# A change to a kernel

A Trainium2 kernel in raw Bass. Each change is traced through the code before it is run; then its result is given, and at the end why.

## The inputs

From the reference program:

~~~python
D_MODEL = 1024
BATCH = 1
SEQ = 1024
DEPTH = 2
DEC_BATCH = 8
DEC_SEQ = 1
PAST_LEN = 256
PAGE_SIZE = 128
N_MIXERS = 2
N_A_LAYERS = (DEPTH + 1) // 2
N_B_LAYERS = DEPTH // 2
WINDOWS = (128, 512, 2048)
DILATIONS = (1, 4, 16)
N_GROUPS = 3
A_HEADS = 8
A_HEAD_DIM = 64
A_BLOCK = 128
R_HEADS = 4
R_QK_DIM = D_MODEL // R_HEADS
R_V_DIM = 2 * R_QK_DIM
R_CHUNK = 128
FFN_HIDDEN = ((8 * D_MODEL + 3 * 256 - 1) // (3 * 256)) * 256
ROPE_THETA = 10000.0
EPS = 1e-6
kernel_name = "dilated_window_retention_hybrid_step"
_drawn_inputs = setup_inputs
def setup_inputs(seed: int = 0) -> dict:
    key = jax.random.key(seed)
    ks = jax.random.split(key, 24)
    f32 = jnp.float32
    def nrm(k, shape, scale):
        return scale * jax.random.normal(k, shape, f32)
    a_width = A_HEADS * A_HEAD_DIM
    r_in = R_HEADS * (2 * R_QK_DIM + 2 * R_V_DIM)
    return {
        "x_prompt": nrm(ks[0], (BATCH, SEQ, D_MODEL), 1.0),
        "x_sample": nrm(ks[1], (DEC_BATCH, DEC_SEQ, D_MODEL), 1.0),
        "cache_kv_g0": nrm(ks[2], (N_A_LAYERS, DEC_BATCH, min(WINDOWS[0], PAST_LEN), 2, A_HEADS, A_HEAD_DIM), 1.0),
        "cache_kv_g1": nrm(ks[3], (N_A_LAYERS, DEC_BATCH, min(WINDOWS[1], PAST_LEN), 2, A_HEADS, A_HEAD_DIM), 1.0),
        "cache_kv_g2": nrm(ks[4], (N_A_LAYERS, DEC_BATCH, min(WINDOWS[2], PAST_LEN), 2, A_HEADS, A_HEAD_DIM), 1.0),
        "state_retention": nrm(ks[5], (N_B_LAYERS, DEC_BATCH, R_HEADS, R_QK_DIM, R_V_DIM), 1.0),
        "mix_norm": 1.0 + nrm(ks[6], (DEPTH, D_MODEL), 0.1),
        "ffn_norm": 1.0 + nrm(ks[7], (DEPTH, D_MODEL), 0.1),
        "a_w_qkv": nrm(ks[8], (N_A_LAYERS, D_MODEL, N_GROUPS * 3 * a_width), D_MODEL ** -0.5),
        "a_q_norm": 1.0 + nrm(ks[9], (N_A_LAYERS, N_GROUPS, A_HEAD_DIM), 0.1),
        "a_k_norm": 1.0 + nrm(ks[10], (N_A_LAYERS, N_GROUPS, A_HEAD_DIM), 0.1),
        "a_w_o": nrm(ks[11], (N_A_LAYERS, a_width, D_MODEL), a_width ** -0.5),
        "r_w_in": nrm(ks[12], (N_B_LAYERS, D_MODEL, r_in), D_MODEL ** -0.5),
        "r_out_norm": 1.0 + nrm(ks[13], (N_B_LAYERS, R_HEADS, R_V_DIM), 0.1),
        "r_w_o": nrm(ks[14], (N_B_LAYERS, R_HEADS * R_V_DIM, D_MODEL), (R_HEADS * R_V_DIM) ** -0.5),
        "f_w_gate": nrm(ks[15], (DEPTH, D_MODEL, FFN_HIDDEN), D_MODEL ** -0.5),
        "f_w_up": nrm(ks[16], (DEPTH, D_MODEL, FFN_HIDDEN), D_MODEL ** -0.5),
        "f_w_down": nrm(ks[17], (DEPTH, FFN_HIDDEN, D_MODEL), FFN_HIDDEN ** -0.5),
    }
def setup_inputs(seed=0):
    import zlib
    import numpy as np
    out = dict(_drawn_inputs(seed))
    spreads = {}
    factors = {'a_q_norm': 2.956}
    for name, (base, spread) in spreads.items():
        noise = np.random.default_rng([zlib.crc32(name.encode()), seed]).standard_normal(out[name].shape)
        drawn = base * np.exp(spread * noise) if base else spread * noise
        out[name] = __import__('jax').numpy.asarray(drawn.astype(out[name].dtype))
    for name, factor in factors.items():
        out[name] = (out[name] * factor).astype(out[name].dtype)
    return out
~~~

## The kernel

This version passes the check below. Parts that the changes do not touch are left out, as marked.

~~~python
from contextlib import ExitStack
import concourse.bass as bass
from concourse import mybir
F32 = mybir.dt.float32
F32R = mybir.dt.float32r
ALU = mybir.AluOpType
ACT = mybir.ActivationFunctionType
AX = mybir.AxisListType
P = 128
D = 1024
KC = D // P
NS, NP = 8, 1024
T = NS + NP
# ... lines 14 to 18 left out
G, H, DH = 3, 8, 64
AW = H * DH
# ... lines 21 to 25 left out
SLOTS = 3
CS = 3
RS = 4
# ... lines 29 to 54 left out
C_ORDER = (2, 3, 4, 5, 6, 7, 0, 1)
# ... lines 56 to 75 left out
def trunk(nc, x, w, c, kv_cache, state_in, y, kv_p, kv_s, ret_p, ret_s, scratch):
    qkv_dram, acc_dram, q_dram, k_dram, v_dram, g_dram = scratch
    ctx = ExitStack()
    def sb(name, shape, dt=F32, scope=None):
        return (scope or ctx).enter_context(nc.sbuf_tensor(name, shape, dt))
# ... lines 81 to 119 left out
    B = ExitStack()
# ... lines 121 to 123 left out
    B = ExitStack()
    rw = sb("rw", [P, RW, 2 * TS], scope=B)
    un = sb("un", [P, 4, TS], scope=B)
    xs2 = sb("xs2", [P, KC, NS], scope=B)
    B.close()
# ... lines 129 to 134 left out
    A = ExitStack()
    hH = sb("hH", [P, KC, T], F32R, A)
    hL = sb("hL", [P, KC, T], F32R, A)
    B = ExitStack()
    xs0 = sb("xs0", [P, KC, NS], scope=B)
    B.close()
# ... lines 141 to 144 left out
    A = ExitStack()
    bS = sb("bS", [P, 2, NS, H], scope=A)
    bl = sb("bl", [NS * H, 4], scope=A)
    B = ExitStack()
    bK = sb("bK", [P, 2, 2, AW], scope=B)
    bQ = sb("bQ", [P, 2, 2, AW], scope=B)
# ... lines 151 to 153 left out
    qkv = sb("qkv", [P, QS, 3, AW], scope=B2)
    aq = sb("aq", [P, 4, P], scope=B2)
    ak = sb("ak", [P, 2, 4, P], scope=B2)
    sc = sb("sc", [P, 2, H, 2 * P], scope=B2)
    pt = sb("pt", [P, H, 2, P], scope=B2)
    al = sb("al", [P, 2, H, DH + 2], scope=B2)
    B2.close()
    B2 = ExitStack()
    cb = sb("cb", [P, CS, G, H, DH + 2], scope=B2)
    cw = sb("cw", [P, 2, G, H], scope=B2)
    cm = sb("cm", [P, 4, H], scope=B2)
    cp = sb("cp", [P, AW], scope=B2)
    bV = sb("bV", [P, NS, 2, AW], scope=B2)
    B2.close()
    B.close()
    B = ExitStack()
# ... lines 170 to 178 stand in the diff
    kd = sb("kd", [P, 2, 2, P], scope=A)
    qd = sb("qd", [P, 2, 2, P], scope=A)
    sT = sb("sT", [P, 2, P], scope=A)
    state = sb("state", [P, 2, RV], scope=A)
    rsq = sb("rsq", [P, 4, P], scope=A)
    rr = sb("rr", [P, 2, P], scope=A)
# ... lines 185 to 195 left out
    head_tables = sb("head_tables", [P, 2 * P + 1 + 2 * NP // P], scope=A)
# ... lines 197 to 204 left out
    decay = head_tables[:, 2 * P:2 * P + 1 + 2 * NP // P]
    g1 = decay[:, 0:1]
    kdec = [decay[:, 1 + ch:2 + ch] for ch in range(NP // P)]
    grow = [decay[:, 9 + ch:10 + ch] for ch in range(NP // P)]
    top.close()
    ps = ctx.enter_context(nc.psum_tensor("ps", [P, 8, 512], F32))
# ... lines 211 to 218 left out
    table_loaded = sem("table_loaded")
# ... lines 220 to 238 left out
    cb_loaded = [sem(f"cb_loaded{b}") for b in range(CS)]
    c_max, c_step, cm_done, cw_exp, co_ready, co_turned, o_hi, o_lo = (sem(n) for n in ("c_max", "c_step", "cm_done", "cw_exp", "co_ready", "co_turned", "o_hi", "o_lo"))
# ... lines 241 to 243 left out
    b_scored, b_turned, b_step, b_exp, b_pturned, b_masked, b_pv, b_diag, b_out = (
        sem(n) for n in ("b_scored", "b_turned", "b_step", "b_exp", "b_pturned", "b_masked", "b_pv",
# ... lines 246 to 281 left out
    with nc.Block() as block:
        @block.gpsimd
        def _(pool):
# ... lines 285 to 304 left out
            for u in range(3, U_WO + SLOTS):
                pp, part = (u - SLOTS) // 2, (u - SLOTS) % 2
# ... lines 307 to 349 left out
        def _(sp):
# ... lines 351 to 357 left out
            for r, m in enumerate(M_ORDER):
                if r >= 3:
                    sp.wait_ge(row_sum, r - 2)
                for part in ([slice(32 * j, 32 * j + 32) for j in range(4)] if m == 0 else [slice(0, P)]):
                    rows = slice(0, 32) if m == 0 else slice(tile_columns(m), tile_columns(m) + P)
                    sp.dma_start(xr[part, r % 3, :], c["x_rows"][rows, :]).then_inc(xr_loaded[r % 3], 16)
# ... lines 364 to 378 left out
            sp.wait_ge(rope_done, G * 2 * MT)
            sp.dma_start(maskP[:, :], c["maskP"]).then_inc(table_loaded, 16)
            sp.dma_start(maskD[:, :], c["maskD"]).then_inc(table_loaded, 16)
            def pieces(src, a):
                g, i = a // 8, a % 8
                if g == 0:
                    return [(slice(0, P), src[i * P:(i + 1) * P, :])]
                if g == 1:
                    return [(slice(0, P), src.rearrange("(l r) n -> r l n", r=4)[i // 2, i % 2 * P:(i % 2 + 1) * P, :])]
                by_residue = src.rearrange("(l r) n -> r l n", r=16)
                return [(slice(q * 64, (q + 1) * 64), by_residue[2 * i + q, :, :]) for q in range(2)]
            def at_load(a, tensors, loaded):
                for s in tensors:
                    for part, src in pieces(qkv_dram[a // 8, s, NS:T, :], a):
                        sp.dma_start(qkv[part, a % QS, s, :], src).then_inc(loaded[a % QS], 16)
            def cache_rows(b, s):
                cols = slice(s * AW, (s + 1) * AW)
                return ((slice(0, P), 0, kv_cache[0][b, :, cols]),
                        (slice(0, 64), 1, kv_cache[1][b, :, cols].rearrange("(l r) n -> l r n", r=4)[:, 0, :]),
                        (slice(64, 80), 1, kv_cache[2][b, :, cols].rearrange("(l r) n -> l r n", r=16)[:, 0, :]),
                        (slice(80, 83), 1, qkv_dram[:, 1 + s, b, :]))
            def sample_load(b):
                if b >= 2:
                    sp.wait_ge(b_scored, b - 1)
                for part, tl, src in cache_rows(b, 0):
                    sp.dma_start(bK[part, b % 2, tl, :], src).then_inc(b_loaded[b % 2], 16)
                for part, tl, g in ((slice(0, P), 0, 0), (slice(0, 64), 1, 1), (slice(64, 80), 1, 2)):
                    n = part.stop - part.start
                    sp.dma_start(bQ[part, b % 2, tl, :], qkv_dram[g, 0, b, :].partition_broadcast(n)).then_inc(b_loaded[b % 2], 16)
                sp.dma_start(bQ[80:83, b % 2, 1, :], qkv_dram[:, 0, b, :]).then_inc(b_loaded[b % 2], 16)
            for b in range(QB):
                sp.wait_ge(stored[b], 16 * (stores_to((G - 1) * 3 * MT, b) + 1))
# ... lines 411 to 417 left out
            for a in range(AU):
                sp.wait_ge(acc_ready, a + 1)
                for part, dst in pieces(acc_dram[a // 8], a):
                    sp.dma_start(dst, al[part, a % 2, :, :].rearrange("p h n -> p (h n)")).then_inc(acc_stored[a % 2], 16)
                if 1 <= a and a + QS - 1 < AU:
                    at_load(a + QS - 1, (2,), av_loaded)
                if a + QS < AU:
                    at_load(a + QS, (0, 1), aqk_loaded)
                if 2 <= a + 1 < NS:
                    sample_load(a + 1)
                if a == NS + 2:
# ... lines 429 to 435 stand in the diff
                if m >= CS:
                    sp.wait_ge(co_ready, m - CS + 1)
                rows = slice(C_ORDER[m] * P, (C_ORDER[m] + 1) * P)
                sp.dma_start(cb[:, m % CS, :, :, :].rearrange("p g h n -> p g (h n)"),
                             acc_dram[:, rows, :].rearrange("g p n -> p g n")).then_inc(cb_loaded[m % CS], 16)
                if m >= 1:
                    for b in (range(2) if m == 1 else range(m, m + 1)):
                        for part, tl, src in cache_rows(b, 1):
                            sp.dma_start(bV[part, b, tl, :], src).then_inc(bv_loaded[b // 2], 16)
            for g in range(G):
                sp.dma_start(kv_s[g][:, 0:kv_s[g].shape[1] - 1, :], kv_cache[g][:, 1:, :]).then_inc(copied, 16)
            for g in range(G):
                n = kv_p[g].shape[0]
                for s in range(2):
                    sp.dma_start(kv_p[g][:, s, :], qkv_dram[g, 1 + s, T - n:T, :]).then_inc(copied, 16)
                    sp.dma_start(kv_s[g][:, kv_s[g].shape[1] - 1, s * AW:(s + 1) * AW], qkv_dram[g, 1 + s, 0:NS, :]).then_inc(copied, 16)
            sp.wait_ge(job_done, J_FFN0)
            sp.dma_start(cosR[:, :], c["cosR"]).then_inc(table_loaded, 16)
            sp.dma_start(sinR[:, :], c["sinR"]).then_inc(table_loaded, 16)
            sp.dma_start(ron[:, :, :], c["ron"]).then_inc(table_loaded, 16)
# ... lines 456 to 561 left out
        def _(act):
# ... lines 563 to 579 left out
            def root(n, x):
                act.wait_ge(sum_done, sum_index(n, x) + 1)
                act.activation(rt[:, T_ORDER[x], :], ps[:, sum_bank(n, x), 0:TS], ACT.Sqrt, bias=epsb, scale=1.0 / D).then_inc(root_ready, 1)
# ... lines 583 to 593 left out
            for n in range(TILES):
# ... lines 595 to 603 left out
                if pp % 3 < 2:
# ... lines 605 to 614 left out
                    if pp % 3 == 0:
                        act.activation(rq[:, k, 0:heads], ss[:, k, 0:heads], ACT.Sqrt, bias=tokn[:, 1, m:m + 1], scale=1.0).then_inc(root_q, 1)
                    else:
                        act.activation(rq[:, k, 0:heads], ss[:, k, 0:heads], ACT.Sqrt, bias=tokn[:, 0, m:m + 1], scale=1.0 / DH).then_inc(root_q, 1)
                    qk_tiles += 1
                else:
# ... lines 621 to 623 left out
                    act.activation(ot[:, n % QB, 0:heads * DH], ps[:, b, 0:heads * DH], ACT.Copy, scale=tokn[:, 2, m:m + 1]).then_inc(drained[b], 1)
                if n == MT - 1:
                    act.activation(tokn[:, 3, :], tokn[:, 0, :], ACT.Sqrt, scale=1.0 / EPS).then_inc(tok_root, 1)
            for b in range(QB):
                act.wait_ge(stored[b], 16 * (stores_to(TILES, b) + 1))
            for b in range(NB):
                act.sem_inc(drained[b], G * QKV_J // NB - len(range(b, TILES, NB)))
            def queries(f):
# ... lines 632 to 634 left out
                act.activation(aq[:, :, :], ps[:, 0, :].rearrange("p (c t) -> p c t", c=4), ACT.Copy).then_inc(aq_ready, 1)
            def exps(f, xs):
                for x in xs:
                    w_ = sc[:, f % 2, x, (0 if AT_PREV[f] else P):2 * P]
                    act.activation(w_, w_, ACT.Exp, bias=al[:, f % 2, x, DH:DH + 1],
                                   accum_out=al[:, f % 2, x, DH + 1:DH + 2]).then_inc(p_ready, 1)
            def turned_odd(a, n):
# ... lines 642 to 644 left out
                if AT_PREV[a]:
                    act.activation(pt[:, 2 * q:2 * q + 2, :, :], src, ACT.Copy).then_inc(pt_ready2, 1)
                else:
                    act.activation(pt[:, 2 * q:2 * q + 2, 1, :], src[:, :, 1, :], ACT.Copy).then_inc(pt_ready2, 1)
            act.wait_ge(table_loaded, 32)
            def exps_half(a, half):
                act.wait_ge(m_ready, 2 * a + half + 1)
                exps(a, EXP_ORDER[4 * half:4 * half + 4])
# ... lines 653 to 658 left out
                turned_odd(a, 3)
                if a + 2 < AU:
                    queries(a + 2)
                if a + 1 < AU:
                    exps_half(a + 1, 0)
                    exps_half(a + 1, 1)
# ... lines 665 to 673 stand in the diff
                    act.activation(oH[:, :, cols], ps[:, 6, :].rearrange("p (c t) -> p c t", c=4), ACT.Copy).then_inc(o_hi, 1)
            act.wait_ge(co_turned, NP // P)
            cols = slice(NS + C_ORDER[-1] * P, NS + (C_ORDER[-1] + 1) * P)
            act.activation(oH[:, :, cols], ps[:, 6, :].rearrange("p (c t) -> p c t", c=4), ACT.Copy).then_inc(o_hi, 1)
            act.wait_ge(b_out, 1)
            act.activation(oH[:, :, 0:NS], ps[:, 7, 0:4 * NS].rearrange("p (c t) -> p c t", c=4), ACT.Copy).then_inc(o_hi, 1)
# ... lines 680 to 706 left out
            def r1_head(h, first):
# ... lines 708 to 710 left out
                if first:
# ... lines 712 to 714 left out
                    act.activation(tokn[:, 3, :], ps[:, 6, 0:2 * MT].rearrange("p (m a) -> p m a", a=2)[:, :, 0], ACT.Sqrt, bias=epsb,
                                   scale=1.0 / D).then_inc(tok_root, 1)
# ... lines 717 to 730 left out
                for u in range(2):
                    unit_cut(4 + u)
                    for q in range(6):
# ... lines 734 to 736 left out
                        if first and u == 0 and q == 0:
                            act.wait_ge(table_loaded, 16 * 8)
                        act.wait_ge(silu_done, h * 12 + (u * 6 + q + 1))
                        act.activation(rw[:, n % RW, 0:TS], rw[:, n % RW, 0:TS], ACT.Copy,
                                       scale=ron[:, h, 2 * u + q % 2:2 * u + q % 2 + 1]).then_inc(gate_ready, 1)
# ... lines 742 to 744 left out
            def ro_head(h, last):
                act.wait_ge(head_loaded, h * 48 + 48)
                def y_cut(ch):
                    act.wait_ge(y_ready, h * 8 + (ch + 1))
                    act.activation(yH[:, :, NS + ch * P:NS + (ch + 1) * P], ry[:, ch % 2, :, :], ACT.Copy).then_inc(y_hi, 1)
                def z_scale(b):
                    act.wait_ge(z_loaded[b % RS], h * (32 * NS // RS) + 32 * (b // RS + 1))
                    act.activation(zS[:, b % RS, :, :], zS[:, b % RS, :, :], ACT.Copy, scale=g1).then_inc(z_scaled, 1)
                def y_root(ch):
                    act.wait_ge(rsum_done, h * 8 + (ch + 1))
                    act.activation(rr[:, ch % 2, :], ps[:, 6, 0:P], ACT.Sqrt, bias=epsb, scale=1.0 / RV).then_inc(rroot_ready, 1)
                for ch in range(8):
                    k = ch % 2
                    act.wait_ge(k_up, h * 8 + (ch + 1))
                    act.activation(kd[:, k, :, :], ps[:, 0, 0:2 * P].rearrange("p (f d) -> p f d", f=2), ACT.Copy,
                                   scale=kdec[ch]).then_inc(kd_ready, 1)
# ... lines 761 to 803 left out
        def _(pe):
# ... lines 805 to 809 left out
            def token_sums():
                for m in range(MT):
                    c0 = tile_columns(m)
                    for p0, p1 in [(0, P)] if m else [(32 * j, 32 * j + 32) for j in range(4)]:
                        mm = pe.matmul(ps[p0:p1, 6, 2 * m:2 * m + 2], acc[:, c0:c0 + p1 - p0], ones[:, 0:2], start=True, stop=True)
# ... lines 815 to 818 left out
            def passes(out, lhs, rhs, base=None):
                n = len(lhs)
                for k in range(n):
                    if base is not None:
                        pe.wait_ge(h_lo, base + k + 1)
                    for q, (a, b) in enumerate(((0, 0), (0, 1), (1, 0))):
                        mm = pe.matmul(out, lhs[k][a], rhs[k][b], start=(k == 0 and q == 0), stop=(k == n - 1 and q == 2))
# ... lines 826 to 829 left out
            def tile_part(s, part, m, b, xs):
                c0 = tile_columns(m)
                if m == 0:
                    for kc in range(part * 4, part * 4 + 4):
                        for j in range(4):
                            mm = pe.matmul(ps[32 * j:32 * j + NS, b, 0:P], xs[:, kc, :], raw[:, s, kc % 4 * AW + j * P:kc % 4 * AW + (j + 1) * P],
                                           start=(kc == 0), stop=(kc == KC - 1))
                    return mm
                for kc in range(part * 4, part * 4 + 4):
                    for q, (x_, w_) in enumerate(((hH, wH), (hH, wL), (hL, wH))):
                        mm = pe.matmul(ps[:, b, :], x_[:, kc, c0:c0 + P], w_[:, s, kc % 4 * AW:(kc % 4 + 1) * AW],
# ... lines 841 to 863 left out
            for pp in range(PAIRS):
                for a in range(3):
                    for part in range(2):
                        if a == 0:
                            unit_ready(2 * pp + part)
                        for n in range(MT * pp + 3 * a, MT * pp + 3 * a + 3):
# ... lines 870 to 874 left out
                            tile_part((2 * pp + part) % SLOTS, part, m, b, xs0).then_inc(job_done, 1)
            def turn(f):
# ... lines 877 to 880 left out
                for p in range(4):
                    mm = pe.transpose(ps[:, 1, p * P:(p + 1) * P], qkv[:, k, 1, p * P:(p + 1) * P], ident[:, :])
                mm.then_inc(k_turned, 1)
                if f:
                    pe.wait_ge(aq_ready, f)
                for p in range(4):
                    mm = pe.transpose(ps[:, 0, p * P:(p + 1) * P], qkv[:, k, 0, p * P:(p + 1) * P], ident[:, :])
                mm.then_inc(q_turned, 1)
            def scores(f):
# ... lines 890 to 893 left out
                for n, x in enumerate(HEAD_ORDER):
                    rows = slice(x // 4 * DH, (x // 4 + 1) * DH)
                    if n == 4 and f >= 2:
                        pe.wait_ge(acc_ready, f - 1)
                    for hf in ((0, 1) if AT_PREV[f] else (1,)):
                        mm = pe.matmul(ps[:, 2 + x // 2, (x % 2) * 256 + hf * P:(x % 2) * 256 + (hf + 1) * P],
                                       aq[rows, x % 4, :], ak[rows, (f + 1 + hf) % 2, x % 4, :], start=True, stop=True)
                    if n in (3, 7):
                        mm.then_inc(s_done, 1)
            def turn_p(a, n):
# ... lines 904 to 907 left out
                for x in (2 * q, 2 * q + 1):
                    for hf in ((0, 1) if AT_PREV[a] else (1,)):
                        mm = pe.transpose(ps[:, 6 + n % 2, (x % 2) * 256 + hf * P:(x % 2) * 256 + (hf + 1) * P],
                                          sc[:, a % 2, x, hf * P:(hf + 1) * P], ident[:, :])
                mm.then_inc(p_turned, 1)
            def values(a):
# ... lines 914 to 918 left out
                for n, q in enumerate(TURN_ORDER):
                    pe.wait_ge((pt_ready, pt_ready2)[n % 2], 2 * a + n // 2 + 1)
                    for x in (2 * q, 2 * q + 1):
                        hd = 2 * (x % 4) + x // 4
                        for hf in halves:
                            mm = pe.matmul(ps[:, 2, x * DH:(x + 1) * DH], pt[:, x, hf, :],
                                           qkv[:, (k - 1 + hf) % QS, 2, hd * DH:(hd + 1) * DH],
                                           start=(hf == halves[0]), stop=(hf == 1))
                mm.then_inc(pv_done, 1)
# ... lines 928 to 935 left out
                for n in range(4):
                    turn_p(a, n)
                if a + 2 < AU:
                    turn(a + 2)
                values(a)
            pe.wait_ge(b_scored, NS)
# ... lines 942 to 948 stand in the diff
                pe.wait_ge(co_ready, m + 1)
                if m:
                    pe.wait_ge(o_lo, m)
                for p in range(4):
                    mm = pe.transpose(ps[:, 6, p * P:(p + 1) * P], cp[:, p * P:(p + 1) * P], ident[:, :])
                mm.then_inc(co_turned, 1)
# ... lines 955 to 962 stand in the diff
                if n in (4, 8, 12):
                    combined(4 + n // 4)
                if n == 0:
                    pe.wait_ge(o_lo, 4)
                if n == KC:
                    pe.wait_ge(o_lo, 6)
# ... lines 969 to 975 stand in the diff
            for m in range(5):
                combined(m)
            out_projection(U_WO, J_WO, oH, oL, before=mixed, n=1)
            def ffn_turn(i, j0, u0, n=None, n_next=None):
                s0, s1 = unit_ready(u0, i, 3), (u0 + 1) % SLOTS
                j = j0
# ... lines 982 to 1008 left out
            def r1_head(h, first):
                jj = 0
                for u in (0, 1, 2, 4, 5):
                    s = unit_ready(U_R1 + u, h, 6)
                    if u == 2:
                        for a in range(3):
                            for part in range(2):
                                if a == 0 and part == 1:
                                    unit_ready(U_R1 + 3, h, 6)
                                for v in range(3 * a, 3 * a + 3):
                                    if part == 0 and v < NB:
# ... lines 1020 to 1022 left out
                                    tile_part((U_R1 + 2 + part) % SLOTS, part, M_ORDER[v], v % NB, xs2).then_inc(job_done, 1)
# ... lines 1024 to 1042 left out
            def ro_head(h, last):
                for q in range(NB):
                    pe.wait_ge(drained[q], free(J_RO + q, h, RO_J))
                def keys(ch):
# ... lines 1047 to 1050 left out
                    for f in range(2):
                        mm = pe.transpose(ps[:, 0, f * P:(f + 1) * P], rkT[:, c_, f, :], ident[:, :])
                    mm.then_inc(k_up, 1)
                    pe.wait_ge(sT_ready, h * 8 + (ch + 1))
                    for f in range(2):
                        mm = pe.matmul(ps[:, 1, 0:P], rkT[:, c_, f, :], rqT[:, c_, f, :], start=(f == 0), stop=(f == 1))
                    mm.then_inc(rs_done, 1)
# ... lines 1058 to 1062 left out
                def samples(b):
# ... lines 1064 to 1067 left out
                    for f in range(2):
                        for j in range(4):
                            mm = pe.matmul(ps[32 * j:32 * j + 32, 7, 0:P], zm[:, f, b, :], zS[:, b % RS, f, j * P:(j + 1) * P],
# ... lines 1071 to 1073 left out
                for ch in range(8):
# ... lines 1075 to 1086 left out
                    for f in range(2):
                        mm = pe.matmul(ps[:, 2 + f, :], kd[:, k, f, :], rv[:, chunk_slot(ch), :], start=(ch == 0), stop=True, skip_group_check=True)
                    mm.then_inc(up_done, 1)
                    pe.wait_ge(sT_ready, h * 8 + (ch + 2))
                    for e in range(4):
                        mm = pe.matmul(ps[:, 4 + k, e * P:(e + 1) * P], rv[:, chunk_slot(ch), e * P:(e + 1) * P], sT[:, k, :],
# ... lines 1093 to 1126 left out
        def _(dve):
            tt, ts, stt = dve.tensor_tensor, dve.tensor_scalar, dve.scalar_tensor_tensor
# ... lines 1129 to 1166 left out
            for n in range(TILES):
# ... lines 1168 to 1193 left out
                tt(qc[:, 0:heads, :], qn[:, 0:heads, :], ropeC[:, m:m + 1, :].broadcast_to([P, heads, DH]), ALU.mult).then_inc(rope_step, 1)
                for a in range(2):
                    tt(qs[:, 0:heads, a * 32:(a + 1) * 32], qn[:, 0:heads, (1 - a) * 32:(2 - a) * 32],
                       ropeS[:, m:m + 1, a * 32:(a + 1) * 32].broadcast_to([P, heads, 32]), ALU.mult).then_inc(rope_step, 1)
# ... lines 1198 to 1206 left out
            def masked(f, half):
                w0 = 0 if AT_PREV[f] else P
                mask = maskD[:, :] if f >= 16 else maskP[:, w0:2 * P]
                dve.wait_ge(s_done, 2 * f + half + 1)
# ... lines 1211 to 1213 left out
            def maxima(f, half):
# ... lines 1215 to 1217 left out
                dve.wait_ge(s_masked, 4 * f + 2 * half + 2)
# ... lines 1219 to 1230 left out
            def sample_scores(b):
                for tl, n, done in ((0, P, b_red), (1, 83, b_scored)):
                    dve.wait_ge(b_prod, 2 * b + tl + 1)
                    dve.tensor_reduce(bS[0:n, tl, b, :], bK[0:n, b % 2, tl, :].rearrange("p (h d) -> p h d", h=H), AX.X, ALU.add)\
                        .then_inc(done, 1)
            dve.wait_ge(table_loaded, 32)
            keys(0)
            for half in range(2):
                masked(0, half)
                maxima(0, half)
            keys(1)
            for a in range(AU):
# ... lines 1243 to 1254 left out
                dve.tensor_copy(al[:, a % 2, :, 0:DH], ps[:, 2, :].rearrange("p (x d) -> p x d", x=H)).then_inc(acc_ready, 1)
                if 1 <= a <= NS:
                    sample_scores(a - 1)
            def low_o(m):
                dve.wait_ge(o_hi, m + 1)
                cols = slice(NS + C_ORDER[m] * P, NS + (C_ORDER[m] + 1) * P)
                tt(oL[:, :, cols], ps[:, 6, :].rearrange("p (c t) -> p c t", c=4), oH[:, :, cols], ALU.subtract).then_inc(o_lo, 1)
            def weights(m):
                c_, k = m % CS, m % 2
                dve.wait_ge(cb_loaded[c_], 16 * (m // CS + 1))
                tt(cm[:, 0, :], cb[:, c_, 0, :, DH], cb[:, c_, 1, :, DH], ALU.min).then_inc(c_max, 1)
                dve.wait_ge(c_max, 3 * m + 1)
                tt(cm[:, 1, :], cm[:, 0, :], cb[:, c_, 2, :, DH], ALU.min).then_inc(c_max, 1)
                dve.wait_ge(c_max, 3 * m + 2)
# ... lines 1269 to 1275 stand in the diff
                dve.wait_ge(c_step, n + 2)
                dve.reciprocal(cm[:, 3, :], cm[:, 2, :]).then_inc(c_step, 1)
                dve.wait_ge(c_step, n + 3)
                tt(cw[:, k, :, :], cw[:, k, :, :], cm[:, 3:4, :].broadcast_to([P, G, H]), ALU.mult).then_inc(c_step, 1)
            dve.wait_ge(b_red, NS)
            dve.wait_ge(b_turned, 1)
            dve.tensor_copy(bP[:, 0:211], ps[0:64, 3, 0:211]).then_inc(b_step, 1)
            dve.wait_ge(b_step, 1)
# ... lines 1284 to 1289 stand in the diff
                tt(bT[0:n, tl, :, :], ps[0:n, 4, tl * 64:(tl + 1) * 64].rearrange("p (a c) -> p a c", a=1).broadcast_to([n, NS, 64]),
                   bM[0:n, :, :], ALU.mult).then_inc(b_masked, 1)
            def combine(m):
                c_, k = m % CS, m % 2
# ... lines 1294 to 1310 stand in the diff
            def out_drain(j0, n, i=0, per_j=0):
                x, d = n // KC, n % KC
                t, j = T_ORDER[x], j0 + n
                dve.wait_ge(job_done, i * per_j + (j + 1))
                tt(xT[:, d, tok(t)], ps[:, j % NB, 0:TS], xT[:, d, tok(t)], ALU.add).then_inc(drained[j % NB], 1)
            def last_drains(n, u0, j0):
                for q in range(KC):
# ... lines 1318 to 1328 left out
            for m, drains in ((5, range(2)), (6, range(2, 6)), (7, range(6, 8))):
                for n in drains:
                    out_drain(J_WO, n)
                combine(m)
            low_o(NP // P - 1)
            for n in range(KC, KC + 4):
# ... lines 1335 to 1341 stand in the diff
            tt(oL[:, :, 0:NS], ps[:, 7, 0:4 * NS].rearrange("p (c t) -> p c t", c=4), oH[:, :, 0:NS], ALU.subtract).then_inc(o_lo, 1)
            for n in range(KC + 6, 2 * KC):
                out_drain(J_WO, n)
            last_drains(1, U_WO, J_WO)
            def ffn_turn(i, j0, u0, n=None, n_next=None, last=False):
                cut_lo(u0 + 2, i, 3)
                h0 = 6 * FG * (j0 == J_FFN1)
                def hidden(p):
# ... lines 1350 to 1353 left out
                    tt(ur[:, p % 3, :], ur[:, p % 3, :], gt[:, p % 3, :], ALU.mult).then_inc(us_ready, 1)
# ... lines 1355 to 1357 left out
                    tt(hidL[:, f, tok(t)], ur[:, p % 3, :], hidH[:, f, tok(t)], ALU.subtract).then_inc(hid_ready, 1)
                for p in range(6):
# ... lines 1360 to 1369 left out
                    tt(gt[:, p % 3, :], ps[:, jg % NB, 0:TS], rt[:, t, :], ALU.mult).then_inc(drained[jg % NB], 1)
                    dve.wait_ge(job_done, i * FFN_J + (ju + 1))
                    tt(ur[:, p % 3, :], ps[:, ju % NB, 0:TS], rt[:, t, :], ALU.mult).then_inc(drained[ju % NB], 1)
# ... lines 1373 to 1376 left out
                for x, t in enumerate(T_ORDER):
                    for d in range(KC):
# ... lines 1379 to 1381 left out
                        tt(xT[:, d, tok(t)], ps[:, j % NB, 0:TS], xT[:, d, tok(t)], ALU.add).then_inc(drained[j % NB], 1)
# ... lines 1383 to 1389 left out
            def r1_head(h, first):
                n = 0
                for u, scale in ((0, 1.0), (1, RQ ** -0.5)):
                    cut_lo(U_R1 + u + 2, h, 6)
                    for x, t in enumerate(T_ORDER):
# ... lines 1395 to 1399 left out
                        if first and u == 0:
                            recip(2, x)
                            dve.wait_ge(table_loaded, 16 * 8)
                            tt(cosR[:, tok(t)], cosR[:, tok(t)], rt[:, t, :], ALU.mult).then_inc(turned_scaled, 1)
                            tt(sinR[:, tok(t)], sinR[:, tok(t)], rt[:, t, :], ALU.mult).then_inc(turned_scaled, 1)
# ... lines 1405 to 1411 left out
                        stt(out=un[:, 0, :], in0=x1, scalar=scale, in1=cosR[:, tok(t)], op0=ALU.mult, op1=ALU.mult).then_inc(rrope_step, 1)
                        stt(out=un[:, 1, :], in0=x2, scalar=scale, in1=sinR[:, tok(t)], op0=ALU.mult, op1=ALU.mult).then_inc(rrope_step, 1)
                        stt(out=un[:, 2, :], in0=x2, scalar=scale, in1=cosR[:, tok(t)], op0=ALU.mult, op1=ALU.mult).then_inc(drained[b2], 1)
                        stt(out=un[:, 3, :], in0=x1, scalar=scale, in1=sinR[:, tok(t)], op0=ALU.mult, op1=ALU.mult).then_inc(drained[b1], 1)
                        dve.wait_ge(rstored[n % RW], r_stored(h, n))
                        dve.wait_ge(rrope_step, steps + 2)
                        tt(rw[:, n % RW, 0:TS], un[:, 0, :], un[:, 1, :], ALU.subtract).then_inc(rrope_step, 1)
# ... lines 1419 to 1421 left out
                        tt(rw[:, n % RW, TS:2 * TS], un[:, 2, :], un[:, 3, :], ALU.add).then_inc(rrope_done, 1)
# ... lines 1423 to 1441 left out
            def ro_head(h, last):
# ... lines 1443 to 1466 left out
                for ch in range(8):
# ... lines 1468 to 1472 left out
                    if ch == 0:
                        dve.wait_ge(zqg_loaded, h * 48 + 48)
                        dve.wait_ge(table_loaded, 16 * 10)
                        for f in range(2):
                            for r in range(4):
                                mm = tt(zm[:, f, :, r * NS:(r + 1) * NS], zq[:, 0, f, :].rearrange("p (a b) -> p b a", a=1).broadcast_to([P, NS, NS]),
# ... lines 1479 to 1532 left out
        for tiles in OUT_TILES:
# ... lines 1534 to 1540 left out
        for half in range(2):
# ... lines 1542 to 1557 left out
def tables():
    import numpy as np
    f = np.float32
    def angles(pos, half):
        inv = (10000.0 ** (-np.arange(half, dtype=f) / f(half)).astype(np.float64)).astype(f)
        ang = (pos.astype(f)[:, None] * inv[None, :]).astype(f).astype(np.float64)
        return np.cos(ang).astype(f), np.sin(ang).astype(f)
    pos = np.concatenate([np.full(NS, 256), np.arange(NP)])
    out = {}
    cos, sin = angles(pos, DH // 2)
    cols = np.stack([np.arange(P) % 32] + [tile_columns(m) + np.arange(P) for m in range(1, MT)], 1)
    out["ropeC"] = np.concatenate([cos[cols], cos[cols]], -1)
    out["ropeS"] = np.concatenate([-sin[cols], sin[cols]], -1)
    cos, sin = angles(pos, RQ // 2)
    out["cosR"], out["sinR"] = cos.T, sin.T
    i = np.arange(P)
    ok_self = i[None, :] <= i[:, None]
    out["maskP"] = np.where(np.concatenate([i[None, :] >= i[:, None], ok_self], 1), 0.0, -1e38)
    out["maskD"] = np.where(ok_self & (i[None, :] // 64 == i[:, None] // 64), 0.0, -1e38)
    out["ident"] = np.eye(P)
    lg = np.log1p(-np.exp2(-5.0 - np.arange(RH))).astype(f).astype(np.float64)
    out["small"] = np.broadcast_to([EPS, 64 * EPS], (P, 2))
    chunks = np.arange(NP // P)
# ... lines 1581 to 1583 left out
    decay[:, :, 9:] = np.exp(P * (chunks + 1.0) * lg[:, None])[:, None]
    out["decay"] = decay
    rel = (i[None, None, :] - i[None, :, None]).astype(np.float64)
    out["dmask"] = np.where(rel >= 0, np.exp(np.maximum(rel, 0) * lg[:, None, None]), 0.0)
    out["qdec"] = np.broadcast_to(np.exp((i + 1.0)[None, :] * lg[:, None])[:, None], (RH, P, P))
    out["eye"] = np.broadcast_to(np.stack([np.eye(NS)] + 3 * [np.zeros((NS, NS))], 1)[None], (P, NS, 4, NS))
# ... lines 1590 to 1597 stand in the diff
           r_w_in, r_out_norm, r_w_o, f_w_gate, f_w_up, f_w_down):
    import numpy as np
    import concourse.bacc as bacc
    from concourse.bass_utils import run_bass_kernel_spmd
    nc = bacc.Bacc("TRN2", target_bir_lowering=False, num_devices=1, dynamic_dma_scratch_size=8192)
    arrays = {}
# ... lines 1604 to 1612 left out
    x = np.concatenate([np.asarray(x_sample)[:, 0], np.asarray(x_prompt)[0]], 0)
# ... lines 1614 to 1616 left out
    norms = np.stack([np.asarray(a)[i] for i in range(2) for a in (mix_norm, ffn_norm)])
    c["x_rows"] = given("x_rows", x)
    c["gains"] = given("gains", chunked(norms))
    qk = np.stack([np.asarray(a_q_norm)[0], np.asarray(a_k_norm)[0]], 1).reshape(2 * G, DH)
    c["qkg"] = given("qkg", np.broadcast_to(qk[None], (P, 2 * G, DH)))
    c["ron"] = given("ron", np.asarray(r_out_norm)[0].reshape(RH, 4, P).transpose(2, 0, 1))
    caches = [np.asarray(a)[0] for a in (cache_kv_g0, cache_kv_g1, cache_kv_g2)]
    kv_cache = [given(f"cache{g}", a.reshape(NS, -1, 2 * AW)) for g, a in enumerate(caches)]
# ... lines 1625 to 1627 left out
    kv_p = [result(f"kv_p{g}", (keep[g], 2, AW)) for g in range(G)]
    kv_s = [result(f"kv_s{g}", (NS, a.shape[1], 2 * AW)) for g, a in enumerate(caches)]
    ret_p = result("ret_p", (RH, RQ, RV))
    ret_s = result("ret_s", (NS, RH, RQ, RV))
    scratch = (kept("qkv_rows", (G, 3, T, AW)), kept("acc_rows", (G, NP, H * (DH + 2))), kept("q_cols", (RH, P, 2, T)),
# ... lines 1633 to 1635 left out
    rows = r["y"].transpose(1, 0, 2).reshape(D, T).T
    out = [rows[NS:][None], rows[:NS][:, None]]
    for g in range(G):
        out.append(r[f"kv_p{g}"].reshape(1, 1, keep[g], 2, H, DH))
        out.append(r[f"kv_s{g}"].reshape(1, NS, -1, 2, H, DH))
# ... lines 1641 to 1643 left out
~~~

## The check

Each version is built for the chip and then run in the instruction-level simulator with its race detector on. The run must end, and the outputs must be finite and agree with the reference within bounds. A version can fail by a data race, a semaphore race, a deadlock, NaN or inf, wrong values, a read of memory that it has not written, or a refusal by the build. The simulator fills memory that was never written with NaN and refuses most reads of bytes that still belong to an earlier tile.

## Change 1, to the kernel above

~~~diff
--- before.py
+++ after.py
@@ -170,9 +170,9 @@
     bP = sb("bP", [NS * H, 2 * P], scope=B)
     bM = sb("bM", [P, NS, NS * H], scope=B)
     bT = sb("bT", [P, 2, NS, NS * H], scope=B)
-    bD = sb("bD", [NS * H, AW], scope=B)
-    bE = sb("bE", [NS * H, NS], scope=B)
-    bA = sb("bA", [NS * H, AW], scope=B)
+    bD = sb("bD", [P, AW // 2], scope=B)
+    bE = sb("bE", [P, 2, NS], scope=B)
+    bA = sb("bA", [P, AW // 2], scope=B)
     B.close()
     A.close()
     A = ExitStack()
@@ -429,7 +429,7 @@
                     sp.wait_ge(b_scored, NS)
                     sp.dma_start(bM[:, :, :], c["blockmask"]).then_inc(table_loaded, 16)
                     sp.dma_start(bD[:, :], c["diagmask"]).then_inc(table_loaded, 16)
-                    sp.dma_start(bE[:, :], c["select"]).then_inc(table_loaded, 16)
+                    sp.dma_start(bE[:, :, :], c["select"]).then_inc(table_loaded, 16)
             for k in range(2):
                 sp.wait_ge(acc_stored[k], 16 + 16 * sum(AT_PIECES[k::2]))
             for m in range(NP // P):
@@ -665,9 +665,18 @@
             act.wait_ge(b_step, 2)
             act.activation(bP[:, 0:211], bP[:, 0:211], ACT.Exp, bias=bl[:, 0:1], accum_out=bl[:, 1:2]).then_inc(b_exp, 1)
             cut_hi(U_WO + 2, J_WO)
-            for m in range(NP // P):
+            def tile_exp(m):
                 act.wait_ge(c_max, 3 * m + 3)
                 act.activation(cw[:, m % 2, :, :], cw[:, m % 2, :, :], ACT.Exp).then_inc(cw_exp, 1)
+            tile_exp(0)
+            for m in range(NP // P):
+                act.wait_ge(c_step, 4 * m + 4)
+                for hh in range(H):
+                    part = cb[:, m % CS, 2, hh, 0:DH]
+                    mult = act.activation(part, part, ACT.Copy, scale=cw[:, m % 2, 2, hh:hh + 1])
+                mult.then_inc(cw_exp, 1)
+                if m + 1 < NP // P:
+                    tile_exp(m + 1)
                 if m:
                     act.wait_ge(co_turned, m)
                     cols = slice(NS + C_ORDER[m - 1] * P, NS + (C_ORDER[m - 1] + 1) * P)
@@ -942,7 +951,7 @@
             pe.wait_ge(acc_ready, AU)
             pe.transpose(ps[0:64, 3, 0:P], bS[:, 0, :, :].rearrange("p b h -> p (b h)"), ident[:, :])
             pe.transpose(ps[0:64, 3, P:P + 83], bS[0:83, 1, :, :].rearrange("p b h -> p (b h)"), ident[0:83, 0:83]).then_inc(b_turned, 1)
-            pe.wait_ge(b_exp, 1)
+            pe.wait_ge(b_step, 4)
             pe.transpose(ps[:, 4, 0:64], bP[:, 0:P], ident[0:64, 0:64])
             pe.transpose(ps[0:83, 4, 64:128], bP[:, P:P + 83], ident[0:64, 0:64]).then_inc(b_pturned, 1)
             def combined(m):
@@ -955,8 +964,10 @@
                 if m == 0:
                     pe.wait_ge(b_masked, 2)
                 pe.wait_ge(bv_loaded[m // 2], 16 * 8)
-                pe.matmul(ps[0:64, 7, :], bT[:, 0, m, :], bV[:, m, 0, :], start=(m == 0), stop=False)
-                mm = pe.matmul(ps[0:64, 7, :], bT[0:83, 1, m, :], bV[0:83, m, 1, :], start=False, stop=(m == NS - 1))
+                for rows, tl in ((slice(0, P), 0), (slice(0, 83), 1)):
+                    for half in range(2):
+                        mm = pe.matmul(ps[64 * half:64 * half + 64, 7, 0:AW // 2], bT[rows, tl, m, :], bV[rows, m, tl, half * (AW // 2):(half + 1) * (AW // 2)],
+                                       start=(m == 0 and tl == 0), stop=(m == NS - 1 and tl == 1))
                 if m == NS - 1:
                     mm.then_inc(b_pv, 1)
             def mixed(n):
@@ -969,7 +980,7 @@
                 if n == 14:
                     pe.wait_ge(b_diag, 1)
                     for p in range(4):
-                        mm = pe.matmul(ps[:, 7, p * NS:(p + 1) * NS], bA[:, p * P:(p + 1) * P], bE[:, :], start=True, stop=True)
+                        mm = pe.matmul(ps[:, 7, p * NS:(p + 1) * NS], bA[:, p % 2 * P:(p % 2 + 1) * P], bE[:, p // 2, :], start=True, stop=True)
                     mm.then_inc(b_out, 1)
                 if n == 2 * KC:
                     pe.wait_ge(o_lo, NP // P + 1)
@@ -1269,7 +1280,7 @@
                 tt(cw[:, k, :, :], cm[:, 1:2, :].broadcast_to([P, G, H]), cb[:, c_, :, :, DH], ALU.subtract).then_inc(c_max, 1)
             def normed_weights(m):
                 c_, k, n = m % CS, m % 2, 4 * m
-                dve.wait_ge(cw_exp, m + 1)
+                dve.wait_ge(cw_exp, 2 * m + 1)
                 tt(cb[:, c_, :, :, DH], cw[:, k, :, :], cb[:, c_, :, :, DH + 1], ALU.mult).then_inc(c_step, 1)
                 dve.wait_ge(c_step, n + 1)
                 dve.tensor_reduce(cm[:, 2, :], cb[:, c_, :, :, DH].rearrange("p g h -> p h g"), AX.X, ALU.add).then_inc(c_step, 1)
@@ -1284,6 +1295,8 @@
             dve.tensor_reduce(bl[:, 0:1], bP[:, 0:211], AX.X, ALU.max, negate=True).then_inc(b_step, 1)
             dve.wait_ge(b_exp, 1)
             dve.reciprocal(bl[:, 2:3], bl[:, 1:2]).then_inc(b_step, 1)
+            dve.wait_ge(b_step, 3)
+            ts(bP[:, 0:211], bP[:, 0:211], bl[:, 2:3], None, ALU.mult).then_inc(b_step, 1)
             dve.wait_ge(b_pturned, 1)
             dve.wait_ge(table_loaded, 16 * 5)
             for tl, n in ((0, P), (1, 83)):
@@ -1294,17 +1307,18 @@
                 if m + 1 < NP // P:
                     weights(m + 1)
                 dve.wait_ge(c_step, 4 * m + 4)
-                for g in range(G):
+                for g in range(2):
                     tt(cb[:, c_, g, :, 0:DH], cb[:, c_, g, :, 0:DH],
                        cw[:, k, g, :].rearrange("p (h a) -> p h a", a=1).broadcast_to([P, H, DH]), ALU.mult)\
                         .then_inc(cm_done, 1)
                 if m + 1 < NP // P:
                     normed_weights(m + 1)
-                dve.wait_ge(cm_done, 4 * m + 3)
+                dve.wait_ge(cm_done, 3 * m + 2)
                 tt(cb[:, c_, 0, :, 0:DH], cb[:, c_, 0, :, 0:DH], cb[:, c_, 1, :, 0:DH], ALU.add).then_inc(cm_done, 1)
-                dve.wait_ge(cm_done, 4 * m + 4)
+                dve.wait_ge(cm_done, 3 * m + 3)
                 if m:
                     low_o(m - 1)
+                dve.wait_ge(cw_exp, 2 * m + 2)
                 tt(cp[:, :].rearrange("p (hp par d) -> p par hp d", hp=4, par=2),
                    cb[:, c_, 0, :, 0:DH].rearrange("p (par hp) d -> p par hp d", par=2),
                    cb[:, c_, 2, :, 0:DH].rearrange("p (par hp) d -> p par hp d", par=2), ALU.add).then_inc(co_ready, 1)
@@ -1335,7 +1349,7 @@
                 out_drain(J_WO, n)
             dve.wait_ge(b_pv, 1)
             dve.wait_ge(b_step, 3)
-            stt(out=bA[:, :], in0=ps[0:64, 7, :], scalar=bl[:, 2:3], in1=bD[:, :], op0=ALU.mult, op1=ALU.mult).then_inc(b_diag, 1)
+            tt(bA[:, :], ps[:, 7, 0:AW // 2], bD[:, :], ALU.mult).then_inc(b_diag, 1)
             for n in range(KC + 4, KC + 6):
                 out_drain(J_WO, n)
             dve.wait_ge(o_hi, NP // P + 1)
@@ -1590,8 +1604,10 @@
     out["gsel"] = i[:, None] % 32 == i[None, :] % 32
     b, h = np.arange(NS * H) // H, np.arange(NS * H) % H
     out["blockmask"] = np.broadcast_to((b[None, :] == np.arange(NS)[:, None])[None], (P, NS, NS * H))
-    out["diagmask"] = h[:, None] == np.arange(AW)[None, :] // DH
-    out["select"] = b[:, None] == np.arange(NS)[None, :]
+    diagonal = h[:, None] == np.arange(AW)[None, :] // DH
+    out["diagmask"] = np.concatenate([diagonal[:, :AW // 2], diagonal[:, AW // 2:]], 0)
+    select = b[:, None] == np.arange(NS)[None, :]
+    out["select"] = np.stack([np.concatenate([select, 0 * select], 0), np.concatenate([0 * select, select], 0)], 1)
     return {k: np.ascontiguousarray(v, dtype=f) for k, v in out.items()}
 def kernel(x_prompt, x_sample, cache_kv_g0, cache_kv_g1, cache_kv_g2, state_retention,
            mix_norm, ffn_norm, a_w_qkv, a_q_norm, a_k_norm, a_w_o,
~~~

### Trace

1. Hunks in diff order.
- Tiles: `bD` and `bA` go from [64,512] to [128,256], and `bE` from [64,8] to [128,2,8].
- SP: the `bE` DMA takes a third index; `table_loaded` counts are unchanged.
- ACT: `tile_exp(m)` is split out. Eight Copy activations per tile scale `cb[:, m%CS, 2, hh, 0:DH]`, and `cw_exp` now rises twice per tile.
- PE: the `bP` transposes wait for `b_step` 4 instead of `b_exp` 1.
- PE: the bV matmuls split into two halves on partitions 0-63 and 64-127 of bank 7, columns 0-255.
- PE: the `b_out` matmuls use `bA[:, p%2*P...]` and `bE[:, p//2, :]`.
- DVE: `normed_weights` waits for `cw_exp` 2m+1. A `ts` normalises `bP`. `combine` multiplies two groups, `cm_done` rises 3 per tile, and a wait for `cw_exp` 2m+2 precedes `cp`. `bA` becomes a plain `tt`.
- Tables: `diagmask` [128,256], `select` [128,2,8].

2. Space and overlay. The scope starts where `bK` started. Bytes per partition: `bP` 0-1023, `bM` to 3071, `bT` to 7167, `bD` to 8191, `bE` to 8255, `bA` to 9279. The old end was 11296, and `bK` plus `bQ` cover 16384, so `cb`, `cw`, `bV` (allocated after `bQ`) stay clear. Do the DMAs into `bD` and `bE` meet live `bK` or `bQ` bytes on partitions 64-127, newly used? SP waits for `b_scored` NS, and each `b_scored` follows the DVE reduction of the product that `b_prod` announces, so both tiles are spent. The DMAs fill all 128 partitions of `bD` and `bE`, so no NaN remains there. `bA` is written whole by the `tt` before it is read.

3. `cw_exp` counts. ACT: `tile_exp(0)` gives 1; mult(0) gives 2; `tile_exp(1)` 3; mult(1) 4; mult(3) 8; `tile_exp(4)` 9; `tile_exp(7)` 15; mult(7) 16. DVE: `normed_weights(0)` wants 1, `normed_weights(4)` 9, `normed_weights(7)` 15; `cp` of tile 0 wants 2, tile 7 wants 16. All increments are ACT's, in queue order, so no other increment can meet a wait.

4. `cm_done` counts. Tile 0: two multiplies reach 2 (wait 3m+2 = 2), the add reaches 3 (wait 3m+3 = 3). Tile 4: starts at 12, waits 14 and 15. Tile 7: starts at 21, waits 23 and 24. `c_step` keeps four per tile: the printed waits n+1, n+2, n+3 and 4m+4 agree.

5. Is the ACT scaling ordered after its inputs? It waits for `c_step` 4m+4, raised by the DVE normalisation of `cw`. DVE had itself waited for `cb_loaded` before the chain that ends there, so the DMA into `cb` is covered. Only the eighth activation increments. Could `cp` read head 0 too early? The Trainium skill's PSUM page gives ScalarE a strict FIFO queue, and engine-attached updates fire on completion; the eight write disjoint columns and stream through the one pipeline in order, so the last completion covers the others. DVE meanwhile writes only groups 0 and 1 of that slot; group 2 column DH was written before `c_step` 4m+1.

6. Buffer reuse. `cw[:, m%2]` is next written by `weights(m+2)` in `combine(m+1)`, after `combine(m)` passed the wait for `cw_exp` 2m+2. `cb` slot m%3 is refilled after `co_ready` m+1, raised by the `cp` add that itself follows that wait. The 2m+2 wait closes both.

7. Does the new ACT order make a cycle? ACT in trip m: mult(m), `tile_exp(m+1)`, then o_hi(m-1). DVE `combine(m)`: `weights(m+1)`, two multiplies, `normed_weights(m+1)`, add, `low_o(m-1)`, wait 2m+2, `cp`.
- m=0: ACT mult(0) needs `c_step` 4; `tile_exp(1)` needs `c_max` 6 from `weights(1)`, first in `combine(0)`. DVE then gets 3 and 2. The lines calling `weights(0)` and `normed_weights(0)` are left out; their requirements on ACT (first exp) come before mult(0).
- m=6: `combine(6)` sits after `out_drain` 2 to 5. ACT holds in `tile_exp(7)` for `c_max` 24 before it copies o_hi(5). Drains 4 and 5 need PE jobs 4 and 5, behind `combined(5)`, which needs `co_ready` 6 and `o_lo` 5. `o_lo` 5 comes from `low_o(4)` in `combine(5)`, needing `o_hi` 5, which ACT gave in trip 5 after `tile_exp(6)` (`weights(6)`, start of `combine(5)`). No job before n = 8 needs `o_lo` 6. So PE proceeds, DVE reaches `weights(7)`, ACT goes on, and `low_o(5)` gets o_hi 6.
- m=7: mult(7) needs `c_step` 32 from `combine(6)`; then co_turned 7 from `combined(6)` at n = 8, whose `co_ready` 7 is already given. No cycle.

8. The sample softmax. DVE `b_step`: copy 1, max 2, reciprocal 3, wait 3, `ts` 4. The wait before `ts` covers the same-engine read of `bl[:, 2:3]`, which the vector page warns is stale otherwise. ACT's exp of `bP` is covered by DVE's `b_exp` wait. PE waits for 4. DVE's later `b_step` 3 is weaker but harmless, since `bl` is no longer read there. `ts` gets a [64,1] fp32 scalar on partitions 0-63, same as `bP`; the second scalar is None with one op.

9. Bank 7 groups. m=0: tl 0 starts half 0 (quadrants 0-1), then half 1 (quadrants 2-3); tl 1 accumulates on both. m=4: all add. m=7, tl 1 stops both, and the last matmul increments `b_pv`. The PSUM page has the first-matmul clear reach only the quadrants written, so neither half clears the other's bits. K is 128 or 83, M 64, N 256 (1024 bytes, one bank); output starts at 0 and 64, both legal column positions. Partitions 64-127 were last read when `pt` was copied out; `acc_ready` AU, waited for by PE, follows `values` and those copies. PE completes in order, so `b_pv` covers half 0.

10. Algebra. Partitions 0-63 hold features 0-255 per (sample, head), 64-127 features 256-511; `diagmask` is split alike. p = 0, 1: columns 0-127, 128-255 with `bE[:, 0]` (select on top, zeros below). p = 2, 3: same columns with `bE[:, 1]` (zeros on top). Zeros meet finite products only. Normalisation, formerly on the output, is now on `bP`: equal up to rounding. The `tt` has one PSUM and one SBUF input. The matmul overwriting bank 7 waits for `b_diag`.

11. Every new wait has its increment, and counts and layouts agree. The riskiest access is ACT's in-place scaling of `cb` group 2 beside DVE; it is closed by `act.wait_ge(c_step, 4 * m + 4)` in front and `dve.wait_ge(cw_exp, 2 * m + 2)` behind. Remaining doubt lies in left-out lines and in one increment covering eight activations. The forecast is a pass.

Verdict before the run: it passes the check (chance of passing: 88 in 100).

### Result

The version passed the check. It also gave the right result on a Trainium2 chip.

## Why change 1 passed

A near version failed with a data race:

~~~text
PsumBankConflict: PSUM bank conflict (core 0): PE WRITE(ps) and the earlier PE WRITE(ps) both use PSUM bank 7, partitions 0-31, and nothing orders them: the earlier instruction is PE instruction #3286 and engine PE is only synchronized with PE instructions through #3260. PSUM collision: two Tensor Engine matmuls from different row tiles (stationary operands at SBUF partitions 0 and 64, tiling mode 64x128) write the same PSUM bank quadrant (partitions 0-127 and 0-127) without ordering. The PE array runs different row tiles of one tiling mode concurrently; on trn2 this is NRT error 1004 (PSUM_COLLISION) at 4 or more fp32 columns per matmul and silently wrong sums at 1-2 columns.
[cut]
~~~

From that version to this one:

~~~diff
--- before.py
+++ after.py
@@ -172,5 +172,5 @@
     bT = sb("bT", [P, 2, NS, NS * H], scope=B)
     bD = sb("bD", [P, AW // 2], scope=B)
-    bE = sb("bE", [P, NS], scope=B)
+    bE = sb("bE", [P, 2, NS], scope=B)
     bA = sb("bA", [P, AW // 2], scope=B)
     B.close()
@@ -430,5 +430,5 @@
                     sp.dma_start(bM[:, :, :], c["blockmask"]).then_inc(table_loaded, 16)
                     sp.dma_start(bD[:, :], c["diagmask"]).then_inc(table_loaded, 16)
-                    sp.dma_start(bE[:, :], c["select"]).then_inc(table_loaded, 16)
+                    sp.dma_start(bE[:, :, :], c["select"]).then_inc(table_loaded, 16)
             for k in range(2):
                 sp.wait_ge(acc_stored[k], 16 + 16 * sum(AT_PIECES[k::2]))
@@ -981,6 +981,5 @@
                     pe.wait_ge(b_diag, 1)
                     for p in range(4):
-                        half = slice(p // 2 * 64, p // 2 * 64 + 64)
-                        mm = pe.matmul(ps[:, 7, p * NS:(p + 1) * NS], bA[half, p % 2 * P:(p % 2 + 1) * P], bE[half, :], start=True, stop=True)
+                        mm = pe.matmul(ps[:, 7, p * NS:(p + 1) * NS], bA[:, p % 2 * P:(p % 2 + 1) * P], bE[:, p // 2, :], start=True, stop=True)
                     mm.then_inc(b_out, 1)
                 if n == 2 * KC:
@@ -1608,5 +1607,6 @@
     diagonal = h[:, None] == np.arange(AW)[None, :] // DH
     out["diagmask"] = np.concatenate([diagonal[:, :AW // 2], diagonal[:, AW // 2:]], 0)
-    out["select"] = np.concatenate([b[:, None] == np.arange(NS)[None, :]] * 2, 0)
+    select = b[:, None] == np.arange(NS)[None, :]
+    out["select"] = np.stack([np.concatenate([select, 0 * select], 0), np.concatenate([0 * select, select], 0)], 1)
     return {k: np.ascontiguousarray(v, dtype=f) for k, v in out.items()}
 def kernel(x_prompt, x_sample, cache_kv_g0, cache_kv_g1, cache_kv_g2, state_retention,
~~~

The place where this change could most easily have broken is the projection at `n == 14`. The value sums now lie in two halves, features 0-255 on partitions 0-63 and features 256-511 on partitions 64-127, and four matmuls write bank 7 from them. The line that keeps it right is `bA[:, p % 2 * P:(p % 2 + 1) * P], bE[:, p // 2, :]`: both operands span all 128 partitions, so all four matmuls use the same full set of array rows. The half is chosen by the zeros that `out["select"]` stacks into `bE`, not by a partition slice.

The near version sliced `bA[half, ...]` and `bE[half, :]`. For p = 0, 1 the stationary operand started at partition 0, for p = 2, 3 at partition 64, and all wrote `ps[:, 7, ...]` on every partition with no wait between them. The message names exactly this: row tiles at 0 and 64, mode 64x128, bank 7, partitions 0-127. Its instruction ids are not tied to p, but the pair is likely p = 1 or 0 against p = 2. The rule comes from the message and the PSUM page: different row tiles may not write one bank and quadrant at once. The value matmuls differ in column tile only, and their outputs lie in different quadrants.

The trace in hindsight. The forecast was right. No step considers row tiles: step 10 closes the projection by algebra and finite zeros, and leaves the real risk, operands that start at different row partitions, unnamed. Step 7 holds: `(6, range(2, 6))` puts drains 2 to 5 before `combine(6)`, and jobs 4 and 5 are behind `combined(5)`. It does not mention `if n == 0: pe.wait_ge(o_lo, 4)`, but `combined(4)` has already waited for the same count, and `low_o(3)` comes in `combine(4)`, so no cycle follows. The wait counts in steps 3, 4 and 8 recount correctly. Step 7 rests on left-out calls of `weights(0)` and `normed_weights(0)`, step 9 partly on the copies of `pt`, whose source `src` is not printed. The pass settles the doubt over one increment for eight activations in the simulator and for the chip run made.

To carry over. When a matmul's result is split across partition halves and then contracted, check whether later matmuls that write one PSUM bank and quadrant take their operands from different row starts with no wait between them; full-height operands with zeros in the unused half avoid it.
